# A change to a kernel

A Trainium2 kernel in Tile. Each change is traced through the code before it is run; then its result is given, and at the end why.

## The inputs

From the reference program:

~~~python
D_MODEL = 1024
BATCH = 1
SEQ = 256
DEPTH = 1
DEC_BATCH = 1
DEC_SEQ = 2048
PAST_LEN = 128
EPS = 1e-6
POOL_WINDOWS = (2, 4, 8, 16)
POOL_GROUPS = len(POOL_WINDOWS)
POOL_WIDTH = D_MODEL
POOL_GDIM = POOL_WIDTH // POOL_GROUPS
FOUR_GROUPS = 4
FOUR_WIDTH = D_MODEL // 2
FOUR_GDIM = FOUR_WIDTH // FOUR_GROUPS
ATTN_HEADS = 4
ATTN_WIDTH = D_MODEL // 2
HEAD_DIM = ATTN_WIDTH // ATTN_HEADS
N_MEM = 256
N_BRANCH = 3
IN_SPLITS = (POOL_WIDTH, POOL_WIDTH, FOUR_WIDTH, FOUR_WIDTH, ATTN_WIDTH, ATTN_WIDTH, N_BRANCH * D_MODEL)
IN_WIDTH = sum(IN_SPLITS)
kernel_name = "gated_pool_fourier_memxattn_encoder"
_drawn_inputs = setup_inputs
def setup_inputs(seed: int = 0) -> dict:
    key = jax.random.key(seed)
    ks = jax.random.split(key, 20)
    f32 = jnp.float32
    nrm = lambda k, shp, s: jax.random.normal(k, shp, f32) * s
    return {
        'x_prompt': nrm(ks[0], (BATCH, SEQ, D_MODEL), 1.0),
        'x_sample': nrm(ks[1], (DEC_BATCH, DEC_SEQ, D_MODEL), 1.0),
        'mem_prompt': nrm(ks[2], (BATCH, N_MEM, D_MODEL), 1.0),
        'mem_sample': nrm(ks[3], (DEC_BATCH, N_MEM, D_MODEL), 1.0),
        'norm_in': 1.0 + nrm(ks[4], (DEPTH, D_MODEL), 0.05),
        'norm_mem': 1.0 + nrm(ks[5], (DEPTH, D_MODEL), 0.05),
        'w_in': nrm(ks[6], (DEPTH, D_MODEL, IN_WIDTH), D_MODEL ** -0.5),
        'w_pool_grp': nrm(ks[7], (DEPTH, POOL_GROUPS, POOL_GDIM, POOL_GDIM), POOL_GDIM ** -0.5),
        'pool_scale': 1.0 + nrm(ks[8], (DEPTH, POOL_WIDTH), 0.05),
        'w_four_grp': nrm(ks[9], (DEPTH, FOUR_GROUPS, FOUR_GDIM, FOUR_GDIM), FOUR_GDIM ** -0.5),
        'w_kv': nrm(ks[10], (DEPTH, D_MODEL, 2 * ATTN_WIDTH), D_MODEL ** -0.5),
        'w_pool_out': nrm(ks[11], (DEPTH, POOL_WIDTH, D_MODEL), POOL_WIDTH ** -0.5),
        'w_four_out': nrm(ks[12], (DEPTH, FOUR_WIDTH, D_MODEL), FOUR_WIDTH ** -0.5),
        'w_attn_out': nrm(ks[13], (DEPTH, ATTN_WIDTH, D_MODEL), ATTN_WIDTH ** -0.5),
        'b_gate': nrm(ks[14], (DEPTH, N_BRANCH * D_MODEL), 0.1),
        'w_o': nrm(ks[15], (DEPTH, D_MODEL, D_MODEL), D_MODEL ** -0.5),
        'norm_f': 1.0 + nrm(ks[16], (D_MODEL,), 0.05),
    }
def setup_inputs(seed=0):
    import zlib
    import numpy as np
    out = dict(_drawn_inputs(seed))
    spreads = {}
    factors = {'norm_mem': 8.0, 'pool_scale': 4.466, 'b_gate': 4.364}
    for name, (base, spread) in spreads.items():
        noise = np.random.default_rng([zlib.crc32(name.encode()), seed]).standard_normal(out[name].shape)
        drawn = base * np.exp(spread * noise) if base else spread * noise
        out[name] = __import__('jax').numpy.asarray(drawn.astype(out[name].dtype))
    for name, factor in factors.items():
        out[name] = (out[name] * factor).astype(out[name].dtype)
    return out
~~~

## The kernel

This version passes the check below. Parts that the changes do not touch are left out, as marked.

~~~python
import math
from contextlib import ExitStack
import numpy as np
import concourse.bass as bass
import concourse.tile as tile
from concourse import mybir
from concourse.masks import make_identity
from concourse._compat import with_exitstack
F32 = mybir.dt.float32
F32R = mybir.dt.float32r
AF = mybir.ActivationFunctionType
ALU = mybir.AluOpType
AX = mybir.AxisListType
P = 128
D = 1024
SP_, SS = 256, 2048
T = SP_ + SS
NB = 3
TB = T // NB
H = TB // 2
# ... lines 21 to 24 left out
PV0, PG0, FV0, FG0, Q0, AG0, MG0 = 0, 1024, 2048, 2560, 3072, 3584, 4096
@with_exitstack
def tile_hybrid_encoder(
    ctx: ExitStack,
    tc: tile.TileContext,
    x_prompt, x_sample, mem_prompt, mem_sample, norm_in, norm_mem, w_in, w_pool, pool_scale,
# ... lines 31 to 33 left out
):
    nc = tc.nc
    left = dict(side="left")
    right = dict(side="right")
    perm = tc.alloc_tile_pool(name="perm", bufs=1, **left)
    psum = tc.alloc_tile_pool(name="psum", bufs=4, space=bass.MemoryType.PSUM)
    dram = tc.alloc_tile_pool(name="dram", bufs=1, space=bass.MemoryType.DRAM)
# ... lines 41 to 46 left out
    def temp(name):
        return perm.tile([P, D], F32, tag="temp", name=name, bufs=7)
    def col(name, k=1):
        return perm.tile([P, 4], F32, tag="col", name=name, bufs=16)[:, :k]
    wp_d = dram.tile([D, D], F32, tag="wp", name="wp_d")
    xr_d = dram.tile([6, P, 2048], F32, tag="xr", name="xr_d")
    xq_d = dram.tile([9, P, 7, D], F32R, tag="xq", name="xq_d")
    q_d = dram.tile([4, P, 2, T], F32R, tag="qd", name="q_d")
    zb_d = dram.tile([4, P, 2, T], F32R, tag="zbd", name="zb_d")
    za_d = dram.tile([8, P, 2, T], F32R, tag="zad", name="za_d")
    ag_d = dram.tile([4, P, T], F32, tag="agd", name="ag_d")
# ... lines 58 to 60 left out
    ms_d = dram.tile([2, D, 512], F32R, tag="ms", name="ms_d")
    kv_d = dram.tile([2, 4, P, D], F32R, tag="kv", name="kv_d")
# ... lines 63 to 78 left out
    def split(hi, lo, src):
        nc.scalar.copy(hi, src)
        nc.vector.tensor_sub(lo, src, hi.bitcast(F32))
    class Stream:
# ... lines 83 to 86 left out
        def add(self, ap, width=D):
            self.src.append((ap, width))
            return len(self.src) - 1
        def load_upto(self, i):
            while self.loaded <= min(i, (self.limit or len(self.src)) - 1):
# ... lines 92 to 95 left out
                if len(ap.shape) == 3:
                    v = v.rearrange("p (a b) -> p a b", a=ap.shape[1])
# ... lines 98 to 100 left out
        def raw(self, i):
            self.load_upto(i)
            self.split_n = max(self.split_n, i + 1)
            return self.raws.pop(i)
        def split_upto(self, i):
            while self.split_n <= min(i, (self.limit or len(self.src)) - 1):
# ... lines 107 to 109 left out
                if k in self.alloc:
                    hl = self.alloc[k](k)
                else:
                    hl = hl_tile(f"hl{k}")
                t = self.raws.pop(k)
                split(hl[:, 0, :width], hl[:, 1, :width], t[:, :width])
                self.hls[k] = hl
                self.split_n += 1
                self.load_upto(k + 4)
        def get(self, i):
            self.split_upto(i + 2)
            return self.hls.pop(i)
    st = Stream()
    ring = {"extra": None, "raw": 0, "hl": 0}
    def raw_tile(name):
        ring["raw"] += 1
        if ring["extra"] and ring["raw"] % 5 == 0:
            return ring["extra"].tile([P, D], F32, tag="raw", name=name)
        return perm.tile([P, D], F32, tag="raw", name=name, bufs=4)
    def hl_tile(name):
        ring["hl"] += 1
        if ring["extra"] and ring["hl"] % 5 in (0, 3):
            return ring["extra"].tile([P, 2, D], F32R, tag="hl", name=name, bufs=2)
        return perm.tile([P, 2, D], F32R, tag="hl", name=name, bufs=3)
# ... lines 134 to 138 left out
    e_pv[0].append(st.add(w_in[0:P, PV0:PV0 + 512], 512))
    e_wp = [st.add(w_pool[0:512, :].rearrange("(a p) f -> p a f", p=P))]
    for d in range(1, 8):
        e_pv[0].append(st.add(w_in[d * P:(d + 1) * P, PV0:PV0 + 512], 512))
        if d >= 6:
            e_fv.append(st.add(ftile(w_in, FV0 + (d - 6) * P)))
    e_fv += [st.add(ftile(w_in, FV0 + g * P)) for g in (2, 3)]
    for ci in range(1, len(chunks)):
        for j in range(2):
            e_tok["x", ci, j] = st.add(x_rows(2 * chunks[ci] + j))
        if ci in MEM_AT:
            e_tok["m", ci, 0] = st.add(m_rows(MEM_AT[ci]))
    e_four = st.add(w_four.rearrange("(g p) f -> p g f", p=P), 512)
    e_wp.append(st.add(w_pool[512:1024, :].rearrange("(a p) f -> p a f", p=P)))
    for d in range(8):
        e_pv[1].append(st.add(w_in[d * P:(d + 1) * P, PV0 + 512:PV0 + D], 512))
    e_v = [st.add(w_kv[256 * i:256 * (i + 1), 512:1024].rearrange("(a p) f -> p a f", p=P)) for i in range(4)]
# ... lines 156 to 163 stand in the diff
                  for c in range(4)]
    e_pair = [[[st.add(ftile(w, c0)) for w, c0, _, _ in pr] for pr in pairs] for _ in range(NB)]
    n_pair = len(st.src)
    eb = []
    for b in range(NB):
        e = {"ya": []}
        e["yb"] = [st.add(ftile(w_four_out, c * P), 512) for c in range(8)]
        e["yc"] = [st.add(ftile(w_attn_out, c * P), 512) for c in range(8)]
        e["ya"] = [st.add(ftile(w_pool_out, c * P)) for c in range(8)]
        e["wo"] = [[st.add(w_o[d * P:(d + 1) * P, :]) for d in range(8)]
                   for _ in range(2)]
        eb.append(e)
    def rms_r(ss, k, nm):
        ms, sd, y, t, r = (col(f"{nm}_{q}", k) for q in ("ms", "sd", "y", "t", "r"))
        nc.vector.tensor_scalar(out=ms, in0=ss, scalar1=1.0 / D, scalar2=EPS, op0=ALU.mult, op1=ALU.add)
# ... lines 179 to 198 left out
    fvw = lf.tile([P, 4, 2, D], F32R, tag="fvw", name="fvw")
    lx = tc.alloc_tile_pool(name="lx", bufs=2, **left)
# ... lines 201 to 204 left out
    def bcast(name, src):
        t = temp(name)
        nc.scalar.dma_start(t, bass.AP(src.tensor, src.offset, [[0, P], [1, D]]))
        return t
    def fold_w(h):
        t = st.raw(e_wp[h])
        split(wpl_t[:, 0], wpl_t[:, 1], t.rearrange("p (a b) -> p a b", a=4))
        st.load_upto(e_wp[h] + 4)
    def fold_tr(h, d):
        i = e_pv[h][d]
        src = st.raw(i)
# ... lines 216 to 218 left out
        hl = hl_tile(f"pvT{h}_{d}")
        split(hl[:, 0, :512], hl[:, 1, :512], ps[:, 0, :])
        st.load_upto(i + 4)
        return hl
    def fold_mm(h, d, hl):
        ps = mm_tile(f"pfold{h}_{d}")
        for g in range(2):
            for k in range(2):
                i = 2 * g + k
                for s, (a, c) in enumerate(SPLITS):
                    nc.tensor.matmul(ps[:, 0, g * 256:(g + 1) * 256], lhsT=hl[:, a, i * P:(i + 1) * P],
                                     rhs=wpl_t[:, c, i, :], start=(k == 0 and s == 0), stop=(k == 1 and s == 2))
        out = temp(f"wfold{h}_{d}")
# ... lines 232 to 234 left out
    def prep(kind, ci, j, t=None):
# ... lines 236 to 239 left out
        nm = f"{kind}{ci}_{j}"
        ss = col(f"ss{nm}")
        xn = temp(f"xn{nm}")
        nc.scalar.activation(xn, t, AF.Square, accum_out=ss)
        r = rms_r(ss, 1, f"r{nm}")
# ... lines 245 to 249 left out
    def prep_all(ci):
        out = [prep("x", ci, 0), prep("x", ci, 1)]
        if ci in MEM_AT:
            out.append(prep("m", ci, 0))
        return out
    def transpose8(xn, nm):
        ps = mm_tile(f"pxt{nm}")
# ... lines 257 to 259 left out
    def spill(dst, a, t, c0, n):
        nc.gpsimd.dma_start(dst[a].rearrange("(d p) t -> p d t", p=P)[:, :, c0:c0 + n], t)
    V, G = nc.vector, nc.gpsimd
    def x_sums(x, ta, tb):
        x11, x21, x12, x22 = x
        V.tensor_sub(ta[:, 0], x12, x11)
        V.tensor_sub(ta[:, 1], x22, ta[:, 0])
        V.tensor_sub(tb[:, 0], x22, x12)
        V.tensor_sub(tb[:, 1], x21, ta[:, 1])
    def quarters(src):
        return [src[j][:, 4 * h:4 * h + 4, :].rearrange("p d t -> p (d t)") for j in range(2) for h in range(2)]
    def trans(ci, xn):
        c = chunks[ci]
        xc = lx.tile([P, 2, 2, 2, 512], F32R, tag="xc", name=f"xc{ci}")
        src = []
        for j in range(2):
            ps = transpose8(xn[j], f"{ci}_{j}")
            r = temp(f"xr{ci}_{j}")
            nc.scalar.copy(r, ps.rearrange("p d t -> p (d t)"))
            src.append(r.rearrange("p (d t) -> p d t", d=8))
            v = ps.rearrange("p (h d) t -> p h (d t)", h=2)
            split(xc[:, j, :, 0, :], xc[:, j, :, 1, :], v)
# ... lines 282 to 295 stand in the diff
        hl = hl_tile(f"mhl{ci}").rearrange("p a (d t) -> p a d t", d=8)
        split(hl[:, 0], hl[:, 1], transpose8(xn, f"m{ci}"))
        for a in range(2):
            spill(ms_d, a, hl[:, a], mt * P, P)
    def fv_mm(hl, ps, groups):
        for g in groups:
            o = flat(ps)[:, g * 256:(g + 1) * 256]
            for d in range(8):
                for s, (a, b) in enumerate(SPLITS):
                    nc.tensor.matmul(o, lhsT=fvw[:, g, a, d * P:(d + 1) * P], rhs=hl[:, :, d // 4, b, (d % 4) * P:(d % 4 + 1) * P],
# ... lines 306 to 324 left out
    hl = fold_tr(0, 0)
    fold_w(0)
    x0 = []
    for j in range(2):
        x0.append(temp(f"x0_{j}"))
# ... lines 330 to 332 left out
    def load_fvw(g):
        t = st.raw(e_fv[g])
        split(fvw[:, g, 0, :], fvw[:, g, 1, :], t)
        st.load_upto(e_fv[g] + 4)
    for d in range(8):
        nxt = fold_tr(0, d + 1) if d < 7 else None
        fold_mm(0, d, hl)
        hl = nxt
        if d in (1, 2):
            xn.append(prep("x", 0, d - 1, x0[d - 1]))
# ... lines 343 to 346 left out
    def make_csw(cs):
        t = st.raw(e_four)
        w4 = hl_tile("w4")
        split(w4[:, 0, :512], w4[:, 1, :512], t[:, :512])
        st.load_upto(e_four + 4)
        ps = mm_tile("pcsw")
        for q in range(2):
            for s, (a, c) in enumerate(SPLITS):
# ... lines 355 to 358 left out
    hl = trans(0, xn)
# ... lines 360 to 363 left out
    for ci in range(nchunk):
        ps = mm_tile(f"pfv{ci}")
        fv_mm(hl, ps, (0, 1))
# ... lines 367 to 375 left out
        fv_mm(hl, ps, (2, 3))
        fv_post(chunks[ci], ps)
        if ci == nchunk - 3:
            cs = perm.tile([P, 2, 2, P], F32R, tag="temp", name="cs", bufs=7)
# ... lines 380 to 383 left out
        if ci >= 1 and tabs:
            t, src = tabs.pop(0)
            nc.gpsimd.dma_start(t, src)
        hl = nhl
# ... lines 388 to 396 left out
    def leaf_odd(g):
        e, o = fe[:, g, :], fo[:, g, :]
        lo = lq.tile([P, D], F32, tag="hodd", name=f"hodd{g}", bufs=2)
# ... lines 400 to 402 left out
        (V if g == 0 else G).tensor_add(v[:, 1, :, ::-1], o[:, 1:513].rearrange("p (m q) -> p m q", q=2),
                                        o[:, 1023:511:-1].rearrange("p (m q) -> p m q", q=2))
        return lo
    def leaf_even(g):
# ... lines 407 to 413 left out
        le = lq.tile([P, D], F32, tag="heven", name=f"heven{g}", bufs=2)
# ... lines 415 to 417 left out
        V.tensor_add(v[:, 0], mq(E[:, 0:256]), mq(E[:, 512:256:-1]))
        V.tensor_sub(v[:, 1], mq(E[:, 0:256]), mq(E[:, 512:256:-1]))
        V.tensor_sub(v[:, 2], mq(E[:, 516:772]), mq(E[:, 1028:772:-1]))
        V.tensor_add(v[:, 3, :, ::-1], mq(E[:, 517:773]), mq(E[:, 1027:771:-1]))
# ... lines 422 to 430 left out
    def u_step(g, lv, sel, nm):
        ps = mm_tile(f"pu_{nm}{g}")
        n = len(sel)
        for i, q in enumerate(sel):
            nc.tensor.matmul(flat(ps)[:, i * P:(i + 1) * P], lhsT=lv[:, i * P:(i + 1) * P],
                             rhs=csw[:, q, g * P:(g + 1) * P], start=True, stop=True)
        src = flat(ps)[:, :n * P]
        if nm == "m":
            u = lq.tile([P, 384], F32, tag="um", name=f"um{g}", bufs=2)
            nc.scalar.copy(u, src)
        elif nm == "e":
            u = lq.tile([P, D], F32, tag="ue", name=f"ue{g}", bufs=2)
            nc.scalar.copy(u, src)
        else:
            u = hl_tile(f"u_{nm}{g}")
            split(u[:, 0, :], u[:, 1, :], src)
        return u
    def dft(o, terms):
        n = len(terms)
        for i, (u, k, t, j) in enumerate(terms):
            for s, (a, c) in enumerate(SPLITS):
                nc.tensor.matmul(o, lhsT=u[:, a, k * P:(k + 1) * P], rhs=t[:, j, c, :],
                                 start=(i == 0 and s == 0), stop=(i == n - 1 and s == 2))
    def dft_odd(g, u):
        ps = mm_tile(f"pdo{g}")
        for h, t in enumerate((podd, qodd)):
# ... lines 457 to 459 left out
    def comb_odd(g, ps):
        pc, f = temp(f"pco{g}"), temp(f"fo{g}")
        x = lq.tile([P, 2, 2, 257], F32, tag="x", name=f"xo{g}", bufs=2)
        pc3 = pc[:, :512].rearrange("p (h j) -> p h j", h=2)
        ps3 = ps[:, 1, :].rearrange("p (h j) -> p h j", h=2)
        nc.scalar.copy(pc[:, :512], ps[:, 0, :])
        V.tensor_add(x[:, 0, :, :256], pc3, ps3)
        V.tensor_sub(x[:, 1, :, :256], pc3, ps3)
        v = f.rearrange("p (s j) -> p s j", s=2)
        V.tensor_sub(v[:, :, 0:256], x[:, :, 0, :256], x[:, :, 1, :256])
        V.tensor_add(v[:, ::-1, 511:255:-1], x[:, :, 0, :256], x[:, :, 1, :256])
        nc.sync.dma_start(fo_d[g * P:(g + 1) * P, :], f)
    def dft_even(g, u, um):
        pe, po, pm = mm_tile(f"pee{g}"), mm_tile(f"peo{g}"), mm_tile(f"pem{g}")
        for q, ps in enumerate((pe, po)):
# ... lines 475 to 485 left out
    def comb_even(g, pe, po, pm):
        pc, f = temp(f"pce{g}"), temp(f"fe{g}")
        x = lq.tile([P, 2, 2, 257], F32, tag="x", name=f"xe{g}", bufs=2)
        pc3 = pc[:, :514].rearrange("p (h j) -> p h j", h=2)
        nc.scalar.copy(pc3, pe[:, :, :257])
        V.tensor_add(x[:, 0], pc3, po[:, :, :257])
        V.tensor_sub(x[:, 1], pc3, po[:, :, :257])
        v = f.rearrange("p (s i t) -> p s i t", s=2, t=2)
        V.tensor_sub(v[:, :, 0:128, 0], x[:, :, 0, 0:128], x[:, :, 1, 0:128])
        V.tensor_add(v[:, ::-1, 255:127:-1, 0], x[:, :, 0, 1:129], x[:, :, 1, 1:129])
        V.tensor_sub(v[:, :, 0:128, 1], x[:, :, 0, 129:257], x[:, :, 1, 129:257])
        V.tensor_add(v[:, ::-1, 255:127:-1, 1], x[:, :, 0, 129:257], x[:, :, 1, 129:257])
        nc.sync.dma_start(fe_d[g * P:(g + 1) * P, :], f)
        pr = temp(f"pcp{g}")
        nc.scalar.copy(pr[:, 0:128], pm[:, 0, :128])
        nc.scalar.copy(pr[:, 256:257], pm[:, 0, 128:129])
        V.tensor_sub(pr[:, 128:256], pr[:, 0:128], pm[:, 1, :128])
        V.tensor_add(pr[:, 383:256:-1], pr[:, 1:128], pm[:, 1, 1:128])
        nc.sync.dma_start(fp_d[g * P:(g + 1) * P, :], pr[:, 128:384])
    hl = fold_tr(1, 0)
    ho = he = hm = uo = None
    for d in range(8):
        nxt = fold_tr(1, d + 1) if d < 7 else None
        fold_mm(1, d, hl)
        hl = nxt
# ... lines 511 to 524 left out
        if g < 3:
            load_mn(mn_t[g], g)
        if g < 2:
            ho = leaf_odd(g + 2)
        pe = dft_even(g, ue, um)
        if g < 3:
            ue, um = u_step(g + 1, he, CSE, "e"), u_step(g + 1, hm, (0, 0, 1), "m")
        comb_even(g, *pe)
        if g < 2:
            he, hm = leaf_even(g + 2)
# ... lines 535 to 541 stand in the diff
        xop[o] = t
        fill_xop(b, o)
# ... lines 544 to 555 stand in the diff
    for i in range(4):
        w = st.get(e_v[i])
        for k in range(2):
            d = 2 * i + k
            for m in range(4):
                for s, (a, c) in enumerate(SPLITS):
# ... lines 562 to 568 stand in the diff
        for a in range(2):
            for m in range(2):
                nc.gpsimd.dma_start(
                    kv_d[r, :, :, 512 + a * 256 + m * P:512 + a * 256 + (m + 1) * P].rearrange("h p c -> p h c"),
                    hl[:, a, m * 512:(m + 1) * 512].rearrange("p (h c) -> p h c", h=4))
    for h in range(4):
        w = st.get(e_k[h])
        ps = mm_tile(f"pk{h}")
        for d in range(8):
            for s, (a, c) in enumerate(SPLITS):
                nc.tensor.matmul(ps[:, 0, :], lhsT=w[:, a, d * P:(d + 1) * P], rhs=mn(c, d),
                                 start=(d == 0 and s == 0), stop=(d == 7 and s == 2))
        kt = lmb.tile([P, 2, 512], F32R, tag="kt", name=f"kt{h}", bufs=2)
        split(kt[:, 0, :], kt[:, 1, :], ps[:, 0, :])
# ... lines 583 to 590 stand in the diff
    la = tc.alloc_tile_pool(name="la", bufs=1, reuse_waits="tile", **left)
    psg = tc.alloc_tile_pool(name="psg", bufs=1, space=bass.MemoryType.PSUM, reuse_waits="tile")
    def ld_tile(pool, name, bufs):
        return pool.tile([P, 800], F32, tag="ld", name=name, bufs=bufs)
    def half_tile(name):
        return la.tile([P, 2, 512], F32R, tag="half", name=name, bufs=2)
    for t in (ld_tile(la, "ld_", 2), half_tile("half_")):
        del t
    ring.update(extra=la, raw=0, hl=0)
# ... lines 600 to 607 stand in the diff
        if not halves:
            t = hl_tile(name).rearrange("p h (a f) -> p h a f", a=2)
            halves.extend((t[:, 0], t[:, 1]))
        return halves.pop(0)
    UW = 784
    def temp_half(name):
        return perm.tile([P, 2, 512], F32R, tag="temp", name=name, bufs=7)
    def z_store(dst, src, b, nm, tile_of=half_tile):
        for hf in range(2):
            t = tile_of(f"{nm}_{hf}")
# ... lines 618 to 623 stand in the diff
            nc.gpsimd.dma_start(t[:, 0:256], fp_d[rows, :])
            nc.gpsimd.dma_start(t[:, 256:512], fe_d[rows, 0:256])
            nc.gpsimd.dma_start(t[:, 512:768], fo_d[rows, 0:256])
        else:
            i0 = 256 + H * (b - 1)
            nc.gpsimd.dma_start(t[:, 0:H], fe_d[rows, i0:i0 + H])
            nc.gpsimd.dma_start(t[:, H:2 * H], fo_d[rows, i0:i0 + H])
    def gate_four(o, f, b):
        if b == 0:
            parts = ((slice(0, 256), slice(0, 256)), (slice(256, TB, 2), slice(256, 512)),
                     (slice(257, TB, 2), slice(512, 768)))
        else:
            parts = ((slice(0, TB, 2), slice(0, H)), (slice(1, TB, 2), slice(H, 2 * H)))
        for so, sf in parts:
            V.tensor_mul(o[:, so], o[:, so], f[:, sf])
    class Pair:
        def __init__(self, b, i):
            self.b, self.i, self.nm = b, i, f"{b}_{i}"
            self.kinds = [pr[2:] for pr in pairs[i]]
            self.ps, self.ops, self.w = {}, {}, None
            self.out = None
        def raws(self):
            if self.w is None:
                i0, i1 = e_pair[self.b][self.i]
                r0, r1 = st.raw(i0), st.raw(i1)
                self.w = {"A11": r0[:, :512], "A12": r0[:, 512:], "A21": r1[:, :512], "A22": r1[:, 512:]}
            return self.w
        def prep(self, op):
            w = self.raws()
            if op == "S3":
                self.tb = temp(f"tb{self.nm}")
                w["S3"], w["S4"] = self.tb[:, :512], self.tb[:, 512:]
                V.tensor_sub(w["S3"], w["A11"], w["A21"])
            elif op == "S2":
                self.ta = temp(f"ta{self.nm}")
                w["S1"], w["S2"] = self.ta[:, :512], self.ta[:, 512:]
                V.tensor_add(w["S1"], w["A21"], w["A22"])
                V.tensor_sub(w["S2"], w["S1"], w["A11"])
            elif op == "S4":
                V.tensor_sub(w["S4"], w["A12"], w["S2"])
            t = w_half(f"w{op}_{self.nm}")
            split(t[:, 0, :], t[:, 1, :], w[op])
            self.ops[op] = t
            if op == "A22":
                st.load_upto(e_pair[self.b][self.i][1] + 5)
        def mm(self, p):
            tag, op, xo, first = PROD[p]
            if first:
                self.ps[tag] = psg.tile([P, 512], F32, tag=f"g{tag}", name=f"g{tag}_{self.nm}",
                                        bufs=2 if tag == "y" else 3)
            o = self.ps[tag][:, :384]
            w, x = self.ops.pop(op), xop[xo]
            for d in range(4):
                for s, (a, c) in enumerate(SPLITS):
# ... lines 678 to 680 left out
        def keep(self, nm):
            t = la.tile([P, 384], F32, tag="keep", name=f"{nm}_{self.nm}", bufs=5)
            nc.scalar.copy(t, self.ps["x"][:, :384])
            return t
        def act(self, k, out, src):
            _, _, kind, idx = pairs[self.i][k]
            if kind in FUNC:
                bias = vecT[:, idx:idx + 1] if kind == "g" else 0.0
                nc.scalar.activation(out, src, FUNC[kind], bias=bias)
            elif out is not src:
                nc.scalar.copy(out, src)
        def store(self, k):
# ... lines 693 to 702 stand in the diff
            def v(ap):
                return ap[:, :384].rearrange("p (c t) -> p c t", c=3)
            if self.out is None:
                self.out = [la.tile([P, 3, 2, P], F32, tag="out", name=f"out{k}_{self.nm}", bufs=4) for k in range(2)]
            o0, o1 = self.out
            if p == 1:
                if self.kinds[0][0] == "fg":
                    self.four = [ld_tile(la, f"four{k}_{self.nm}", 2) for k in range(2)]
                    for k in range(2):
                        load_four(self.four[k], self.kinds[k][1], self.b)
                self.s1 = self.keep("s1")
            elif p == 6:
                self.u2 = self.keep("u2")
            elif p == 5:
                u4 = self.keep("u4")
                V.tensor_add(o1[:, :, 1, :], v(u4), v(self.ps["z"]))
            elif p == 2:
                V.tensor_add(o0[:, :, 0, :], v(self.s1), v(self.ps["y"]))
            elif p == 3:
                self.act(0, o0[:, :, 1, :], v(self.ps["x"]))
                if pairs[self.i][0][2] in FUNC:
                    self.act(0, o0[:, :, 0, :], o0[:, :, 0, :])
                self.store(0)
            elif p == 4:
                V.tensor_add(o1[:, :, 0, :], v(self.u2), v(self.ps["z"]))
                if pairs[self.i][1][2] in FUNC:
# ... lines 729 to 746 stand in the diff
            nc.gpsimd.memset(U[:, 0:8], 0.0)
            nc.gpsimd.memset(U[:, 264:272], 0.0)
            nc.gpsimd.dma_start(U[:, 8:264], pv_d[c][:, 0:256])
            nc.gpsimd.dma_start(U[:, 272:792], pv_d[c][:, 256:776])
        else:
            n = min(T, TB * (b + 1) + HALO) - (TB * b - HALO)
            if n < UW:
# ... lines 754 to 780 stand in the diff
    seq = []
    for b in range(NB):
        pr = plist[b]
        seq += [(q, p) for p in ALONE for q in pr[:2]]
        for n in range(2, NP - 2):
            seq += [(pr[n + dn], p) for dn, p in ORDER if n + dn >= 2]
        tail = [(pr[NP - 3], 3), (pr[NP - 3], 4)]
        for p in ALONE:
            seq += [(q, p) for q in pr[NP - 2:]]
            if tail:
                seq.append(tail.pop(0))
    last_use = {}
# ... lines 793 to 817 stand in the diff
    psum = tc.alloc_tile_pool(name="psum2", bufs=4, space=bass.MemoryType.PSUM, reuse_waits="tile")
    ring["extra"] = None
    lb = tc.alloc_tile_pool(name="lb", bufs=1, reuse_waits="tile", **left)
    nf = lb.tile([P, D], F32, tag="nf", name="nf")
    lw = tc.alloc_tile_pool(name="lw", bufs=1, reuse_waits="tile", **left)
    rz = tc.alloc_tile_pool(name="rz", bufs=1, reuse_waits="tile", **right)
    st.limit = None
    def zt(k, name):
        return rz.tile([P, 2, TB], F32R, tag=f"z{k}", name=name, bufs=(4, 4, 5)[k])
    def load_z(k, name, src, b, eng=nc.gpsimd):
        t = zt(k, name)
        eng.dma_start(t.bitcast(F32), src[:, :, b * TB:(b + 1) * TB].bitcast(F32))
        return t
    def load_zb(b, eng=nc.gpsimd):
        return [load_z(0, f"zb{b}_{g}", zb_d[g], b, eng) for g in range(4)]
    def v2(ap):
        return ap.rearrange("p (a b) -> p a b", a=2)
    def z_split(z, src):
        split(z[:, 0, :], z[:, 1, :], src)
    def load_cols(src, name, b):
        t = ld_tile(lw, name, 5)
        nc.sync.dma_start(t[:, :TB], src[:, b * TB:(b + 1) * TB])
        return t
    ZC = ((0, H), (H, H))
    def proj(i, rhs, nd, nm):
        w = st.get(i)
        ps = mm_tile(nm)
        for d in range(nd):
            for s, (a, c) in enumerate(SPLITS):
                for j, (c0, n) in enumerate(ZC):
# ... lines 848 to 852 left out
    class Attention:
        def __init__(self, b):
            self.b = b
            self.k, self.v, self.q, self.sm, self.pT, self.zc = {}, {}, {}, {}, {}, {}
            self.sg = {}
# ... lines 858 to 861 left out
        def load(self, h):
            b = self.b
            for r in self.reqs():
                t = lw.tile([P, 2, 256], F32R, tag="k", name=f"k{b}_{h}_{r}", bufs=4)
                nc.gpsimd.dma_start(t, kv_d[r, h, :, 0:512].rearrange("p (a m) -> p a m", a=2))
                self.k[h, r] = t
        def load_v(self, h):
            b = self.b
            for r in self.reqs():
                t = lw.tile([P, 2, 2, P], F32R, tag="v", name=f"v{b}_{h}_{r}", bufs=4)
                nc.gpsimd.dma_start(t, kv_d[r, h, :, 512:1024].rearrange("p (a m c) -> p a m c", a=2, m=2))
                self.v[h, r] = t
        def load_q(self, h, eng=nc.gpsimd):
            self.q[h] = load_z(2, f"q{self.b}_{h}", q_d[h], self.b, eng)
        def scores(self, h):
            b, q = self.b, self.q.pop(h)
            for hf in range(2):
                ps = mm_tile(f"ps{b}_{h}_{hf}")
                for t in range(3):
                    tt = 3 * hf + t
                    for s, (a, c) in enumerate(SPLITS):
# ... lines 883 to 889 left out
                pe = temp(f"pe{b}_{h}_{hf}")
# ... lines 891 to 898 left out
        def turn(self, h):
            b = self.b
            for hf in range(2):
                ps = mm_tile(f"pt{b}_{h}_{hf}")
                pe = self.sm.pop((h, hf))
                for m in range(2):
                    for t in range(3):
                        nc.tensor.transpose(ps[:, m, t * P:(t + 1) * P],
                                            pe[:, t * 256 + m * P:t * 256 + (m + 1) * P], ident)
                z = zt(2, f"pT{b}_{h}_{hf}")
                split(v2(z[:, 0, :]), v2(z[:, 1, :]), ps[:, :, :H])
                self.pT[h, hf] = z
        def values(self, h):
            b = self.b
            sg = self.sg.pop(h)
            ps = mm_tile(f"po{b}_{h}")
            for hf in range(2):
                z = self.pT.pop((h, hf))
                segs = ((0, 256, 0), (256, 128, 1)) if (b == 0 and hf == 0) else ((0, H, 1),)
                for c0, n, r in segs:
                    for m in range(2):
                        for s, (a, c) in enumerate(SPLITS):
                            nc.tensor.matmul(ps[:, hf, c0:c0 + n], lhsT=self.v[h, r][:, a, m, :],
                                             rhs=z[:, c, m * H + c0:m * H + c0 + n],
                                             start=(m == 0 and s == 0), stop=(m == 1 and s == 2))
            nc.vector.tensor_mul(v2(sg[:, :TB]), v2(sg[:, :TB]), ps[:, :, :H])
# ... lines 925 to 941 stand in the diff
    at.load(0)
    at.load_q(0, nc.sync)
    nc.scalar.dma_start(nf, bass.AP(norm_f.tensor, norm_f.offset, [[0, P], [1, D]]))
    for b in range(NB):
        e = eb[b]
        last = b == NB - 1
        class Loads:
            def __init__(self, todo, ahead):
                self.todo, self.ahead, self.done = todo, ahead, []
            def get(self, i):
                while len(self.done) <= min(i + self.ahead, len(self.todo) - 1):
                    k = len(self.done)
                    self.done.append(self.todo[k](k))
                return self.done[i]
        def gates(k, ahead=3):
            return Loads([lambda c, k=k, b=b: load_cols(g_d[8 * k + c], f"g{k}_{b}_{c}", b) for c in range(8)], ahead)
        lg = gates(1, 2)
        if b == 0:
            lg.get(0)
            partial = None
        for c in range(8):
            sg = lg.get(c)
            ps = proj(e["yb"][c], y_rhs(zb), 4, f"pyb{b}_{c}")
# ... lines 965 to 972 stand in the diff
            nc.vector.tensor_add(partial[:, c, :], partial[:, c, :], sg[:, :TB])
        lg = gates(2)
        for c in range(8):
            za[c] = load_z(0 if c < 4 else 2, f"za{b}_{c}", za_d[c], b)
        for c in range(8):
            sg = lg.get(c)
            merge(c, sg, proj(e["yc"][c], y_rhs(at.zc), 4, f"pyc{b}_{c}"))
        m = {}
        lg = gates(0, 1)
        for c in range(8):
            sg = lg.get(c)
            merge(c, sg, proj(e["ya"][c], y_rhs(za), 8, f"pya{b}_{c}"))
            m[c] = zt(1 if c < 4 else 2, f"m{b}_{c}")
# ... lines 986 to 992 stand in the diff
            at.load(0)
            at.load_q(0)
        if last:
            lw.release()
            rw = tc.alloc_tile_pool(name="rw", bufs=1, reuse_waits="tile", **left)
            for i in e["wo"][0][2:]:
                st.alloc[i] = lambda k: rw.tile([P, 2, D], F32R, tag="wo", name=f"wo{k}", bufs=6)
        def load_x(t):
            x = temp(f"xr{t}")
# ... lines 1002 to 1010 left out
        def o_post(t, h, ps, eng):
            nc.vector.tensor_add(h, h, flat(ps))
            junk = temp(f"hq{t}")
# ... lines 1014 to 1019 left out
        for gr in range(2):
            tts = [6 * b + 3 * gr + t for t in range(3)]
            xt = [load_x(t) for t in tts]
            if last and gr == 1:
                for t, h in zip(tts[:2], xt):
# ... lines 1025 to 1028 left out
                t, h = tts[2], xt[2]
                junk = temp(f"hq{t}")
# ... lines 1031 to 1048 left out
            for d in range(8):
                w = st.get(e["wo"][gr][d])
                wres.append(w)
                for t in range(3):
                    o_mm(tts[t], ps[t], d, w)
            for t in range(3):
                o_post(tts[t], xt[t], ps[t], nc.gpsimd)
# ... lines 1056 to 1068 left out
def _table(fn, ns, ks, scale, width=None):
# ... lines 1070 to 1072 left out
    if width is not None and width > t.shape[1]:
        t = np.concatenate([t, np.zeros((t.shape[0], width - t.shape[1]))], 1)
    r = -t.shape[0] % P
    if r:
        t = np.concatenate([t, np.zeros((r, t.shape[1]))], 0)
    s = _split12(t).reshape(2, -1, P, t.shape[1])
# ... lines 1079 to 1119 left out
        half = wd // 2
# ... lines 1121 to 1128 left out
_SHAPES = {
    "x_prompt": (SP_, D), "x_sample": (SS, D), "mem_prompt": (256, D), "mem_sample": (256, D),
    "norm_in": (D,), "norm_mem": (D,), "w_in": (D, 7168), "w_pool_grp": (D, 256), "pool_scale": (D,),
    "w_four_grp": (512, P), "w_kv": (D, D), "w_pool_out": (D, D), "w_four_out": (512, D),
    "w_attn_out": (512, D), "b_gate": (3072,), "w_o": (D, D), "norm_f": (D,),
}
_CONSTS = ["t_cs", "t_podd", "t_qodd", "t_evn", "t_p44x", "t_pp", "t_pq", "t_edge"]
_OUTS = [(SP_, D), (SS, D)]
def kernel(**inputs):
    import concourse.bacc as _bacc
    from concourse.bass_utils import run_bass_kernel_spmd as _run
# ... lines 1140 to 1142 left out
    for name in list(_SHAPES) + _CONSTS:
# ... lines 1144 to 1146 left out
        args.append(nc.dram_tensor(f"in_{name}_dram", a.shape, mybir.dt.from_np(a.dtype), kind="ExternalInput").ap())
    for i, shape in enumerate(_OUTS):
        args.append(nc.dram_tensor(f"out_{i}_dram", shape, F32, kind="ExternalOutput").ap())
    with tile.TileContext(nc, schedule_with_timeline_sim=True) as tc:
        with tc.manual_schedule(engines={mybir.EngineType.Pool}):
# ... lines 1152 to 1154 left out
    return y[0].reshape(1, SP_, D), y[1].reshape(1, SS, D)
~~~

## The check

Each version is built for the chip and then run in the instruction-level simulator with its race detector on. The run must end, and the outputs must be finite and agree with the reference within bounds. A version can fail by a data race, a semaphore race, a deadlock, NaN or inf, wrong values, a read of memory that it has not written, or a refusal by the build. The simulator fills memory that was never written with NaN and refuses most reads of bytes that still belong to an earlier tile. Tile gives a tile its slot at its first write; tiles of one tag take their slots in the order in which the code first writes them, while other ready work may be reordered; a deadlock over slots is found when the kernel is built.

## Change 1, to the kernel above

~~~diff
--- before.py
+++ after.py
@@ -156,8 +156,8 @@
     e_k = [st.add(ftile(w_kv, h * P)) for h in range(4)]
     st.limit = len(st.src)
     pairs = [((wp_d, c * P, "pv", c), (wp_d, (c + 4) * P, "pv", c + 4)) for c in range(4)]
+    pairs += [((w_in, FG0 + g * P, "fg", g), (w_in, FG0 + (g + 2) * P, "fg", g + 2)) for g in range(2)]
     pairs += [((w_in, PG0 + c * P, "pg", c), (w_in, PG0 + (c + 4) * P, "pg", c + 4)) for c in range(4)]
-    pairs += [((w_in, FG0 + g * P, "fg", g), (w_in, FG0 + (g + 2) * P, "fg", g + 2)) for g in range(2)]
     pairs += [((w_in, Q0 + h * P, "q", h), (w_in, AG0 + h * P, "ag", h)) for h in range(4)]
     for k in (1, 2, 0):
         pairs += [((w_in, MG0 + 1024 * k + c * P, "g", 8 * k + c), (w_in, MG0 + 1024 * k + (c + 4) * P, "g", 8 * k + c + 4))
@@ -282,14 +282,14 @@
             if c >= 3:
                 nc.gpsimd.dma_start(xr_d[c - 3][:, j * D:(j + 1) * D], r)
         if c < 3:
-            nc.gpsimd.dma_start(xq_d[c][:, 0:2, :], xc[:, 0].rearrange("p h a f -> p h (a f)"))
-            nc.gpsimd.dma_start(xq_d[c][:, 2, :], xc[:, 1, 1].rearrange("p a f -> p (a f)"))
+            nc.gpsimd.dma_start(xq_d[c][:, 0:3:2, :], xc[:, 0].rearrange("p h a f -> p h (a f)"))
+            nc.gpsimd.dma_start(xq_d[c][:, 1, :], xc[:, 1, 1].rearrange("p a f -> p (a f)"))
             ts = [temp(f"xt{ci}_{k}").rearrange("p (o f) -> p o f", o=2) for k in range(2)]
             x_sums(quarters(src), *ts)
             for k in range(2):
                 hl = hl_tile(f"xth{ci}_{k}").rearrange("p o (a f) -> p o a f", a=2)
                 split(hl[:, :, 0, :], hl[:, :, 1, :], ts[k])
-                nc.gpsimd.dma_start(xq_d[c][:, 3 + 2 * k:5 + 2 * k, :], hl.rearrange("p o a f -> p o (a f)"))
+                nc.gpsimd.dma_start(xq_d[c][:, 3 + k:6 + k:2, :], hl.rearrange("p o a f -> p o (a f)"))
         return xc
     def trans_mem(ci, xn):
         mt = MEM_AT[ci]
@@ -535,7 +535,7 @@
     lq.release()
     rp.release()
     rx = tc.alloc_tile_pool(name="rx", bufs=1, reuse_waits="tile", **right)
-    XOPS = (0, 5, 4, 1, 3, 2, 6)
+    XOPS = (0, 4, 5, 2, 3, 1, 6)
     xop = {}
     def load_xop(b, o):
         t = rx.tile([P, 3, 2, 4, P], F32R, tag=f"xo{o}", name=f"xo{b}_{o}")
@@ -544,12 +544,15 @@
     def fill_xop(b, o):
         nc.gpsimd.dma_start(xop[o].rearrange("p c a d t -> p c (a d t)"),
                             xq_d[3 * b:3 * b + 3].rearrange("c p o f -> p c o f")[:, :, o, :])
-    for o in XOPS:
-        xop[o] = rx.tile([P, 3, 2, 4, P], F32R, tag=f"xo{o}", name=f"xo0_{o}")
+    def fill_all():
+        for o in XOPS:
+            xop[o] = rx.tile([P, 3, 2, 4, P], F32R, tag=f"xo{o}", name=f"xo0_{o}")
+            fill_xop(0, o)
     lmb = tc.alloc_tile_pool(name="lmb", bufs=1, reuse_waits="tile", **left)
     for i in range(3, 4):
         mn_t.append(lmb.tile([P, 2, 2, 512], F32R, tag=f"mn{i}", name=f"mn{i}"))
         load_mn(mn_t[i], i)
+    fill_all()
     def mn(c, d):
         return mn_t[d // 2][:, c, d % 2, :]
     pv = [mm_tile("pv0"), mm_tile("pv1")]
@@ -562,7 +565,6 @@
                     nc.tensor.matmul(pv[m // 2][:, m % 2, :], lhsT=mn(a, d)[:, m * P:(m + 1) * P],
                                      rhs=w[:, c, k * 512:(k + 1) * 512],
                                      start=(d == 0 and s == 0), stop=(d == 7 and s == 2))
-        fill_xop(0, XOPS[i])
     for r in range(2):
         hl = lmb.tile([P, 2, D], F32R, tag="vhl", name=f"vhl{r}", bufs=1)
         split(hl[:, 0, :], hl[:, 1, :], flat(pv[r]))
@@ -583,8 +585,6 @@
         for r in range(2):
             nc.gpsimd.dma_start(kv_d[r, h, :, 0:512].rearrange("p (a m) -> p a m", a=2),
                                 kt[:, :, r * 256:(r + 1) * 256])
-        if h < 3:
-            fill_xop(0, XOPS[4 + h])
     lmb.release()
     lm.release()
     psum.release()
@@ -600,8 +600,8 @@
     st.limit = n_pair
     DST = {"ag": ag_d, "pv": pv_d, "pg": pg_d, "g": g_d}
     FUNC = {"ag": AF.Silu, "fg": AF.Silu, "pg": AF.Silu, "g": AF.Sigmoid}
-    PROD = {1: ("x", "A11", 0, True), 6: ("x", "S2", 4, False), 5: ("x", "S1", 3, False), 3: ("x", "S4", 2, False),
-            2: ("y", "A12", 1, True), 7: ("z", "S3", 5, True), 4: ("z", "A22", 6, False)}
+    PROD = {1: ("x", "A11", 0, True), 6: ("x", "S2", 5, False), 5: ("x", "S1", 3, False), 3: ("x", "S4", 1, False),
+            2: ("y", "A12", 2, True), 7: ("z", "S3", 4, True), 4: ("z", "A22", 6, False)}
     ORDER = ((0, 1), (0, 7), (-1, 3), (0, 6), (-1, 4), (0, 2), (0, 5))
     halves = []
     def w_half(name):
@@ -618,6 +618,7 @@
             split(t[:, 0, :H], t[:, 1, :H], src[:, hf * H:(hf + 1) * H])
             c0 = b * TB + hf * H
             nc.gpsimd.dma_start(dst[:, :, c0:c0 + H], t[:, :, :H])
+            yield 0.3, 1
     def load_four(t, g, b):
         rows = slice(g * P, (g + 1) * P)
         if b == 0:
@@ -693,10 +694,12 @@
             _, _, kind, idx = pairs[self.i][k]
             b, o = self.b, self.out[k].rearrange("p c j t -> p (c j t)")
             if kind == "q":
-                z_store(q_d[idx], o, b, f"qs{self.nm}")
+                for _ in z_store(q_d[idx], o, b, f"qs{self.nm}"):
+                    pass
             elif kind == "fg":
                 gate_four(o, self.four[k], b)
-                z_store(zb_d[idx], o, b, f"zs{self.nm}_{k}")
+                for _ in z_store(zb_d[idx], o, b, f"zs{self.nm}_{k}"):
+                    pass
             else:
                 nc.gpsimd.dma_start(DST[kind][idx][:, b * TB:(b + 1) * TB], o)
         def post(self, p):
@@ -729,18 +732,26 @@
                     self.act(1, o1, o1)
                 self.store(1)
     def x_prep(c):
-        src = []
-        for j in range(2):
-            t = temp(f"xl{c}_{j}")
-            nc.gpsimd.dma_start(t, xr_d[c - 3][:, j * D:(j + 1) * D])
-            src.append(t.rearrange("p (d t) -> p d t", d=8))
-        x = quarters(src)
-        ts = [temp(f"xt{c}_{k}").rearrange("p (o f) -> p o f", o=2) for k in range(2)]
-        x_sums(x, *ts)
-        for o, v in enumerate((x[0], x[1], x[3], ts[0][:, 0], ts[0][:, 1], ts[1][:, 0], ts[1][:, 1])):
-            hl = half_tile(f"xp{c}_{o}")
-            split(hl[:, 0, :], hl[:, 1, :], v)
-            nc.gpsimd.dma_start(xq_d[c][:, o, :], hl.rearrange("p a f -> p (a f)"))
+        for e in range(2):
+            x = temp(f"xl{c}_{e}").rearrange("p (o f) -> p o f", o=4)
+            src = xr_d[c - 3].rearrange("p (j h e f) -> p j h e f", j=2, h=2, e=2)
+            nc.gpsimd.dma_start(x[:, 0:2, :], src[:, :, 0, e, :])
+            nc.gpsimd.dma_start(x[:, 2:4, :], src[:, ::-1, 1, e, :])
+            yield 0, 3
+            t = temp(f"xt{c}_{e}").rearrange("p (o f) -> p o f", o=4)
+            V.tensor_sub(t[:, 0:2], x[:, 1:3], x[:, 0:2])
+            yield 0.3, 0
+            V.tensor_sub(t[:, 2], x[:, 2], t[:, 0])
+            V.tensor_sub(t[:, 3], x[:, 3], t[:, 2])
+            yield 0.35, 0
+            dst = xq_d[c].rearrange("p o (a e f) -> p o a e f", a=2, e=2)
+            for o, v in ((0, x[:, 0:1]), (1, x[:, 2:4]), (3, t[:, 0:2]), (5, t[:, 2:4])):
+                n = v.shape[1]
+                hl = half_tile(f"xp{c}_{e}_{o}").rearrange("p o (a f) -> p o a f", a=2)[:, :n]
+                split(hl[:, :, 0, :], hl[:, :, 1, :], v)
+                for q in range(n):
+                    nc.gpsimd.dma_start(dst[:, o + q, :, e, :], hl[:, q])
+                yield 0.3, 1
     def pooling(pool, bufs, store, b, c):
         U, sg = ld_tile(pool, f"U{b}_{c}", bufs), ld_tile(pool, f"pgl{b}_{c}", bufs)
         if b == 0:
@@ -754,27 +765,32 @@
                 nc.gpsimd.memset(U[:, n:UW], 0.0)
             nc.gpsimd.dma_start(U[:, 0:n], pv_d[c][:, TB * b - HALO:TB * b - HALO + n])
         nc.gpsimd.dma_start(sg[:, :TB], pg_d[c][:, b * TB:(b + 1) * TB])
+        yield 0, 4
         uw = 792 if b == 0 else UW
         g = c // 2
         w = 2 << g
         psc = vecT[:, 24 + c:25 + c]
         s = temp(f"s2_{b}_{c}")
         V.tensor_add(s[:, 1:uw], U[:, 0:uw - 1], U[:, 1:uw])
+        yield 0.47, 0
         sh = 1
         for lvl in range(g):
             sn = temp(f"s{4 << lvl}_{b}_{c}")
             V.tensor_add(sn[:, 2 * sh:uw - 2 * sh], s[:, sh:uw - 3 * sh], s[:, 3 * sh:uw - sh])
             s = sn
             sh *= 2
+            yield 0.47, 0
         edges = {0: ((8, 0), (256, 1), (272, 0)), 1: (), 2: ((768, 1),)}[b]
         for j0, side in edges:
             V.tensor_mul(s[:, j0:j0 + 8], s[:, j0:j0 + 8], edge[:, g, side, :])
         V.scalar_tensor_tensor(out=s[:, 8:uw - 8], in0=s[:, 8:uw - 8], scalar=1.0 / w, in1=U[:, 8:uw - 8],
                                op0=ALU.mult, op1=ALU.subtract)
+        yield 0.5, 0
         for o0, s0, n in (((0, 8, 256), (256, 272, 512)) if b == 0 else ((0, 8, TB),)):
             V.scalar_tensor_tensor(out=sg[:, o0:o0 + n], in0=s[:, s0:s0 + n], scalar=psc,
                                    in1=sg[:, o0:o0 + n], op0=ALU.mult, op1=ALU.mult)
-        store(sg[:, :TB])
+        yield 0.47, 0
+        yield from store(sg[:, :TB])
     ALONE = (1, 7, 6, 2, 5, 3, 4)
     NP = len(pairs)
     plist = [[Pair(b, i) for i in range(NP)] for b in range(NB)]
@@ -793,25 +809,46 @@
     for k, (q, p) in enumerate(seq):
         last_use[q.b, PROD[p][2]] = k
     POOL_C = (0, 6, 1, 7, 2, 4, 3, 5)
+    def beside(b, i):
+        todo = []
+        if b > 0 and i == 6:
+            todo += [pooling(la, 2, lambda v, c=c: z_store(za_d[c], v, b - 1, f"za{b - 1}_{c}"), b - 1, c) for c in POOL_C]
+        if b + 1 < NB and i == 2:
+            todo += [x_prep(3 * (b + 1) + k) for k in range(3)]
+        return [[0, t] for t in todo]
+    side, debt = [], 0.0
+    OWN = {"A11": 0.3, "S3": 0.6, "S2": 0.95, "S4": 0.6, "A22": 0.3, "A12": 0.3, "S1": 0.3}
     AHEAD = 8
-    with tc.manual_schedule(engines={mybir.EngineType.PE}):
-        for k in range(-AHEAD, len(seq)):
+    hand = {getattr(mybir.EngineType, e) for e in ("PE", "DVE", "Activation")}
+    with tc.manual_schedule(engines=hand):
+        for k in range(-AHEAD, len(seq) + 1):
+            if k > 0:
+                q, p = seq[k - 1]
+                q.post(p)
+                if p in (5, 2, 4):
+                    debt += 0.27
             if k + AHEAD < len(seq):
                 q, p = seq[k + AHEAD]
                 q.prep(PROD[p][1])
-            if k < 0:
+                debt += OWN[PROD[p][1]]
+            if k < 0 or k == len(seq):
                 continue
             q, p = seq[k]
             q.mm(p)
-            q.post(p)
-            if p == 5 and q.b + 1 < NB and q.i in (6, 12, 18):
-                x_prep(3 * (q.b + 1) + (6, 12, 18).index(q.i))
-            if p == 5 and q.b > 0 and 5 <= q.i < 20 and q.i % 2:
-                c = POOL_C[(q.i - 5) // 2]
-                pooling(la, 2, lambda v, b=q.b - 1, c=c: z_store(za_d[c], v, b, f"za{b}_{c}"), q.b - 1, c)
+            if p == 1:
+                side += beside(q.b, q.i)
+            debt = max(0.0, debt - 1.0)
+            while side and debt < 0.8 and side[0][0] <= k:
+                try:
+                    cost, wait = next(side[0][1])
+                    debt += cost
+                    side[0][0] = k + wait + 1 if wait else k
+                except StopIteration:
+                    side.pop(0)
             o = PROD[p][2]
             if q.b + 1 < NB and last_use[q.b, o] == k:
                 load_xop(q.b + 1, o)
+    assert not side, len(side)
     la.release()
     psg.release()
     rx.release()
@@ -925,17 +962,17 @@
             self.zc[h] = zt(1, f"zc{b}_{h}")
             z_split(self.zc[h], sg[:, :TB])
         def step(self, i):
-            if 1 <= i - 1 < 5:
-                self.values(i - 2)
-            if 0 <= i - 1 < 4:
-                self.turn(i - 1)
-                self.load_v(i - 1)
-                self.sg[i - 1] = load_cols(ag_d[i - 1], f"agl{self.b}_{i - 1}", self.b)
             if 0 <= i < 4:
                 self.scores(i)
                 if i + 1 < 4:
                     self.load(i + 1)
                     self.load_q(i + 1)
+            if 0 <= i - 2 < 4:
+                self.turn(i - 2)
+                self.load_v(i - 2)
+                self.sg[i - 2] = load_cols(ag_d[i - 2], f"agl{self.b}_{i - 2}", self.b)
+            if 0 <= i - 3 < 4:
+                self.values(i - 3)
     at = Attention(0)
     st.load_upto(eb[0]["yb"][3])
     zb = load_zb(0, nc.sync)
@@ -965,8 +1002,7 @@
             if c == 0:
                 partial = lw.tile([P, 8, TB], F32, tag="partial", name=f"partial{b}")
             nc.vector.tensor_mul(v2(partial[:, c, :]), v2(sg[:, :TB]), ps[:, :, :H])
-            if 1 <= c < 7:
-                at.step(c - 1)
+            at.step(c)
         za = {}
         def merge(c, sg, ps):
             nc.vector.tensor_mul(v2(sg[:, :TB]), v2(sg[:, :TB]), ps[:, :, :H])
@@ -986,7 +1022,9 @@
             z_split(m[c], partial[:, c, :])
             if c % 2 and not last:
                 pc = 4 * b + c // 2
-                pooling(lw, 5, lambda v, c=pc: z_store(za_d[c], v, NB - 1, f"za{NB - 1}_{c}", temp_half), NB - 1, pc)
+                for _ in pooling(lw, 5, lambda v, c=pc: z_store(za_d[c], v, NB - 1, f"za{NB - 1}_{c}", temp_half),
+                                 NB - 1, pc):
+                    pass
         if not last:
             zb = load_zb(b + 1)
             at = Attention(b + 1)
~~~

### Trace

1. Hunks, in order.
 - `pairs`: fg pairs move to indices 4, 5; pg to 6-9; NP stays 26.
 - `trans`: slots of `xq_d` are renumbered.
 - `XOPS`, `fill_all`: operand tiles are filled in one group before the kv matmuls; the `fill_xop` calls inside the loops are removed.
 - `PROD`: operand indices follow the renumbering.
 - `z_store`, `x_prep`, `pooling` become generators. `x_prep` uses two `temp` tiles and four `half` tiles per e.
 - Main loop: `post` runs one step later. `beside`, `side` and `debt` place the side work. PE, DVE and Activation are all in `manual_schedule`.
 - `Attention.step`: turn is two steps late, values three; `at.step(c)` runs for all eight c.
 - The tail `pooling` is drained with `for`.

2. Renumbering. `quarters` gives (x11, x21, x12, x22) = (j0h0, j0h1, j1h0, j1h1). `xq_d[c][:, 0:3:2, :]` puts x11 in 0 and x21 in 2; slot 1 is x22. For ts, `3 + k:6 + k:2` gives 3, 5 for k=0 and 4, 6 for k=1. So x12-x11 is 3, x22-x12 is 4, ta[1] is 5, tb[1] is 6. PROD moved S2 4→5, S3 5→4, S4 2→1, A12 1→2; S1 keeps 3 and A22 keeps 6. All agree.

3. New `x_prep`. `x[:, 0:2]` is h=0, j=0,1: x11, x12. `x[:, 2:4]` is `::-1` in j with h=1: x22, x21. t[0:2] = x12-x11, x22-x12; t[2] = x22-t0; t[3] = x21-t2. The destinations 0, 1-2, 3-4 and 5-6 match step 2. Values are consistent.

4. Is `xq_d` for block 1 written before `load_xop(1, o)`? The generators start at pair 2 and `load_xop` comes only at the last uses of block 0, near its end. Three chunks cost 11.1 in `debt` and need at least about 72 steps; about 160 remain. This closes.

5. Slots of `temp` (7). Pairs hold at most four in the ALONE phases, and `x_prep` or `pooling` two. Six fit.

6. Slots of `ld` in `la`: two. `four` takes both for each fg pair, at `post(1)`. ORDER for n=5 is (5,1), (5,7), (4,3), (5,6), (4,4), (5,2), (5,5). So the loads of pair 5's `four` are written before `gate_four` of pair 4 has been written. They are `nc.gpsimd.dma_start`; the first waits for `gate_four(4, k=0)` and the second for `gate_four(4, k=1)`. The outer `manual_schedule(engines={...Pool})` keeps Pool in code order, so all later Pool DMAs stand behind these loads. Does any DVE or Activation instruction ahead of `gate_four(4,1)` need one of those later Pool DMAs? Side work also writes `half` tiles, whose stores go on gpsimd; `half` has two slots. The timing must be computed.

7. Sequence positions for b=0: k=0..13 are the two ALONE pairs; n=2 has five entries because `n + dn >= 2` drops pair 1 (k=14..18); n=3 starts at 19, n=4 at 26, n=5 at 33. So (5,1) is k=33, posted at k=34; (4,3) is k=35, posted at 36; (4,4) is k=37, posted at 38.

8. `debt` by hand. Preps at k=-8..-1 sum to 4.3. After the subtraction: k=0 3.6; 1 2.9; 2 2.5; 3 2.1; 4 1.4; 5 0.7; 6 0; it then stays at 0 or 0.22 to k=14. At k=14 `x_prep(3)` is appended and issues its loads with `yield 0, 3`, so it is ready at 18.
 - k=18: debt 0; both subtract steps and half o=0; debt 0.95, ready at 20.
 - k=19: 0.95+0.27+0.6-1 = 0.82.
 - k=20: 0.42; half o=1; 0.72, ready at 22.
 - k=21: 0.67. k=22: 0; half o=3; ready at 24.
 - k=24: 0; half o=5; ready at 26. k=26: e=1 loads; ready at 30.
 - k=30: 0; subtracts and half o=0; 0.95, ready at 32.
 - k=31: 0.95+0.27+0.3-1 = 0.52. k=32: 0.09; half o=1; 0.39, ready at 34.
 - k=33: 0.39+0.27+0.6-1 = 0.26; not ready.
 - k=34: `post(5,1)` writes the `four` loads; 0.26+0.6-1 gives 0; half o=3 of e=1 is then written, with its two Pool stores after the `four` loads. Ready at 36.

9. Now follow the slots. The half of o=3 (k=34) holds one of the two. At k=36 `post(4,3)` runs `self.store(0)`: `gate_four`, then `z_store` with two halves. hf0 takes the second slot. hf1 must wait for the half of o=3 or hf0 to be released.
 - Both stores are Pool DMAs behind the load of pair 5's second `four` tile.
 - That load waits for a free `ld` slot. The first freed slot (four0 of pair 4) went to pair 5's first tile, so this one needs `gate_four(4, k=1)`.
 - `gate_four(4, k=1)` is a DVE instruction written at k=38, after hf1's split `nc.scalar.copy(hi, src)` and `nc.vector.tensor_sub(lo, ...)`. DVE and Activation now also hold code order, so it cannot pass.
 The cycle is: hf1 split → half store on Pool → `four` load → `gate_four(4,1)` → hf1 split.

10. Could the cycle open? A free Activation or DVE order would let `gate_four(4,1)` go ahead, but `hand` holds both. A Pool reordering would let the half store pass, but the outer context names Pool; whether the inner context replaces it is not printed, and the nesting is read as keeping it. More slots would help, but `half_tile` has `bufs=2` and `load_four` tiles have `bufs=2`. The Trainium skill says the ScalarE, VectorE and GpSimdE queues are strict FIFO, so the instruction order once fixed cannot save it on the engine.

11. Pooling and `four` at b=2, i=6: `pooling` loads U behind pair 5's `four`. Its first V instruction comes five steps later, after `post(5,4)`, and the halves of (4,1) were stored before. This alone closes.

12. Attention: `scores(i)` precedes `turn(i-2)`, giving six `pe` temps of seven; z tag 2 holds at most pT(i-2) twice and pT(i-3) twice, four of five. `values` for h=0..3 fall at steps 3..6, within c=0..7. `fill_all` writes the tiles from `xq_d[0..2]`, stored in `trans`. These close.

13. Weighing. The arithmetic, renumbering and coverage hold. The one fault is the slot cycle of step 9, met in block 0 when the `four` tiles of pair 5 queue on Pool while `x_prep` still takes `half` tiles. It does not depend on timing, since the order is fixed in code. The remaining doubt is whether Pool keeps code order inside the nested context. The forecast is a deadlock over slots found at the build.

Verdict before the run: it deadlocks (chance of passing: 22 in 100).

### Result

The version deadlocked.

~~~text
DeadlockException: Deadlock detected!
Tile raw70_4112 (needed by I-4113, InstDMACopy from kernel.py::98) is waiting for a slot of tag 'raw' of pool 'la' (bufs=1); all of that tag's slots are held by raw65_3626.
Tile raw67_3792 (needed by I-3793, InstDMACopy from kernel.py::98) is waiting for a slot of tag 'raw' of pool 'perm' (bufs=4); all of that tag's slots are held by raw62_3475, raw63_3477, raw64_3624, raw66_3790.
Tile zs0_4_0_1_3783 (needed by I-3784, InstTensorCopy from kernel.py::80) is waiting for a slot of tag 'half' of pool 'la' (bufs=2); all of that tag's slots are held by xp3_1_3_3752, zs0_4_0_0_3779.
Tile four1_0_5_3726 (needed by I-3730, InstDMACopy from kernel.py::625) is waiting for a slot of tag 'ld' of pool 'la' (bufs=2); all of that tag's slots are held by four0_0_5_3725, four1_0_4_3577.
If the tiles on a line above must be live at the same time, raise bufs= for their tag or give some of them another tag.
  line 1188, in kernel: with tile.TileContext(nc, schedule_with_timeline_sim=True) as tc:
~~~

## Trying a fix

Step 9 found this fault. `four1_0_5` waits for the `ld` slot that `four1_0_4` holds, and `zs0_4_0_1` for a `half` slot held by `xp3_1_3` and `zs0_4_0_0`, whose stores stand behind it on Pool. The repair writes pair 5's loads after `gate_four(4, k=1)`.

~~~diff
--- before.py
+++ after.py
@@ -710,8 +710,4 @@
             o0, o1 = self.out
             if p == 1:
-                if self.kinds[0][0] == "fg":
-                    self.four = [ld_tile(la, f"four{k}_{self.nm}", 2) for k in range(2)]
-                    for k in range(2):
-                        load_four(self.four[k], self.kinds[k][1], self.b)
                 self.s1 = self.keep("s1")
             elif p == 6:
@@ -721,4 +717,8 @@
                 V.tensor_add(o1[:, :, 1, :], v(u4), v(self.ps["z"]))
             elif p == 2:
+                if self.kinds[0][0] == "fg":
+                    self.four = [ld_tile(la, f"four{k}_{self.nm}", 2) for k in range(2)]
+                    for k in range(2):
+                        load_four(self.four[k], self.kinds[k][1], self.b)
                 V.tensor_add(o0[:, :, 0, :], v(self.s1), v(self.ps["y"]))
             elif p == 3:
~~~

`post(5,2)` follows `post(4,4)`, so both `ld` slots have their last reader written before the new loads, and product 3 still finds `self.four` ready. The raw waits look like followers of the stopped vector order. The nearest remaining risk is block 2, where pooling loads at pair 6 wait for `gate_four(5, k=1)`; the half stores before it have free slots. Faults hidden in the attention part or the hand order weigh more. Chance of passing: 77 in 100.

The patched version passed the check.

The pass confirms the cause: with pair 5's `four` loads written after `gate_four(4, k=1)`, the order closes at every slot. The patch cures the fault. It gives up lead: the loads are written at k=39 instead of 34, with `gate_four(5, k=0)` at 43. The pooling loads at pair 6 in block 2, which wait for `gate_four(5, k=1)`, also passed; the patched version was not run on a chip.

## Why change 1 failed

The rule comes from the code and the message: `ld` and `half` have two slots each, and Pool, DVE and Activation keep the written order, so the reader that frees an `ld` slot must be written before any half that has to wait for a slot whose store stands behind the reusing load.

The first kernel also loaded under `p == 1`. There the `fg` pairs were 8 and 9, and no `x_prep` or `pooling` half stood between the loads of pair 9 and the stores of pair 8. Only PE joined Pool in `manual_schedule`; neither difference was run in isolation.

On a chip. The build stops while the instructions are being ordered, so no program exists and nothing reaches a chip.

The trace in hindsight. The forecast of a deadlock was right. Steps 6 to 9 decided it and hold: recounting gives (5,1) at k=33, (4,3) at 35 and (4,4) at 37, each posted one later, and the `debt` sums put the o=3 half of e=1 at k=34.

Step 10 rested on a reading of the nested context, "the nesting is read as keeping it"; the result fits that reading. Its claim that a free Activation or DVE order would let `gate_four(4,1)` go ahead is wrong for either engine alone: the gate and the add before it are DVE work behind hf1's `tensor_sub`, and the `act` between them is Activation work behind hf1's `nc.scalar.copy`, so both orders would have to be free. Step 12 rested partly on left-out lines; the patched version keeps that code and passed. Step 11 treated b=2 only, though `beside` also starts pooling at b=1, behind `x_prep`.

To carry over. When a change fixes the written order of more engines, check each load that reuses a slot on an ordered DMA queue: the instruction that releases the slot must not stand, on its own ordered engine, behind work that needs a later transfer on that queue.
